# Transformer layers with gated mixing, feed-forward, attention and a 32-expert mixture

A Trainium2 kernel in raw Bass, and a series of changes to it. Each change is traced through the code, then its result is given.

The program appends instructions to five queues, one per engine, and emits them in a block; `Queue.op` adds one to its engine's semaphore and the ACT, DVE and POOL queues also wait for their own previous operation. SBUF buffers lie at fixed offsets, the weights queued by `plan` stream through a ring of five raw buffers under one DMA semaphore each, and matmul results pass through eight PSUM banks whose release tokens are kept in `ps_free`. Constants are packed into one DRAM array and loaded into `CST` by three DMAs under the semaphores `idn` and `cst`. In the expert stage every token gets a rank within each chosen expert; ranks below `CAP` take one of 32 slots per expert and run through `gather`, `gate_up`, `down` and `scatter`, four experts to a gather. Ranks from `CAP` on keep their weight in `WL`, which together with `FLAG` serves the path in `general`.

## The inputs

The reference program's inputs, by name, type and shape:

~~~text
x: float32 [1, 256, 1024]
p: float32 [1, 1, 256, 256]
g_mix_pre: float32 [1, 1024]
w_in: float32 [1, 1024, 8192]
w_sgu_s: float32 [1, 8, 128, 128]
b_sgu_s: float32 [1, 8, 128]
g_sgu_v: float32 [1, 1024]
b_sgu_v: float32 [1, 1024]
w_sgu_out: float32 [1, 1024, 1024]
w_dw: float32 [1, 31, 1, 1024]
b_dw: float32 [1, 1024]
g_conv_ln: float32 [1, 1024]
b_conv_ln: float32 [1, 1024]
w_conv_out: float32 [1, 1024, 1024]
w_pool: float32 [1, 4, 256, 256]
s_pool: float32 [1, 1024]
w_pool_out: float32 [1, 1024, 1024]
w_out: float32 [1, 1024, 1024]
g_mix_post: float32 [1, 1024]
g_ffn_pre: float32 [1, 1024]
w_ffn_in: float32 [1, 1024, 5632]
w_ffn_out: float32 [1, 2816, 1024]
g_ffn_post: float32 [1, 1024]
w_ple: float32 [1, 256, 1024]
w_ple_gate: float32 [1, 1024, 1024]
c_2: float32 [1, 1024]
w_ada_2: float32 [1, 1024, 6144]
b_ada_2: float32 [1, 6144]
g_mix_2: float32 [1, 1024]
w_in_2: float32 [1, 1024, 3072]
g_dil_out_2: float32 [1, 512]
g_sb_out_2: float32 [1, 512]
w_out_2: float32 [1, 1024, 1024]
g_ffn_2: float32 [1, 1024]
w_group_2: float32 [1, 1024, 4]
w_expert_2: float32 [1, 1024, 32]
w_gate_2: float32 [1, 32, 1024, 512]
w_up_2: float32 [1, 32, 1024, 512]
w_down_2: float32 [1, 32, 512, 1024]
g_final_2: float32 [1024]
~~~

## The kernel

This version passes the check below. Parts that the changes do not touch are left out, as marked.

~~~python
from contextlib import ExitStack
import numpy as np
import concourse.bass as bass
from concourse import mybir
F32 = mybir.dt.float32
F32R = mybir.dt.float32r
ALU = mybir.AluOpType
ACTF = mybir.ActivationFunctionType
AX = mybir.AxisListType.X
T = 256
D = 1024
NFF = 22
NE = 32
EPS = 1e-6
WIN = (2, 4, 8, 16)
NRAW = 5
CAP = 14
BIG = 1e30
def constants():
    p = np.arange(128)
    at, parts, n = {}, [], 0
    def put(name, a):
        nonlocal n
        a = np.asarray(a, np.float32).reshape(128, -1)
        at[name] = (n, a.shape[1])
        parts.append(a)
        n += a.shape[1]
    put("ident", np.eye(128))
    put("ones", np.ones((128, 128)))
    put("mean", np.full((128, 128), 1.0 / D))
    put("upto", p[:, None] >= p[None, :])
    put("before", p[:, None] < p[None, :])
    put("sgum", (p[:, None] // 64) <= (p[None, :] // 64))
    dist = np.concatenate([p[:, None] - p[None, :], p[:, None] + 128 - np.arange(256)[None, :]], 1)
    count = ((dist >= 0) & (dist <= 128)) * 1.0 + ((dist >= 0) & (dist % 4 == 0)) + ((dist >= 0) & (dist % 16 == 0))
    put("dist", np.where(count > 0, dist, 1e30))
    put("count", count)
    sb = np.concatenate([np.where(p[:, None] < p[None, :], 0.0, -BIG), np.zeros((128, 128)),
                         np.where(p[:, None] < p[None, :], 0.0, -BIG)], 1)
    put("sbneg", sb)
    put("invc", np.tile(np.stack([1.0 / np.minimum(np.arange(1, 17), w) for w in WIN]).reshape(1, -1), (128, 1)))
    put("eps", np.full((128, 1), EPS))
    put("one", np.ones((128, 1)))
    put("zero", np.zeros((128, 1)))
    put("iota", np.tile(np.arange(32)[None], (128, 1))); put("slot", np.tile(np.where(np.arange(32) < CAP, np.arange(32), -7)[None], (128, 1)))
    return np.concatenate(parts, 1), at
class Tok:
    def __init__(self, sem, val):
        self.sem, self.val = sem, val
def flat(waits):
    for w in waits:
        if isinstance(w, list):
            yield from flat(w)
        else:
            yield w
class Queue:
    def __init__(self, sem, chained):
        self.sem, self.chained, self.n, self.items, self.last = sem, chained, 0, [], None
    def op(self, fn, *waits):
        if self.chained and self.last:
            waits = (*waits, self.last)
        self.n += 1
        self.last = Tok(self.sem, self.n)
        self.items.append((fn, waits, (self.sem, 1)))
        return self.last
    def quiet(self, fn, *waits):
        self.items.append((fn, waits, None))
    def dma(self, dst, src, sem, *waits):
        self.items.append((lambda e: e.dma_start(dst, src), waits, (sem, 16)))
    def wait(self, *waits):
        self.items.append((None, waits, None))
    def emit(self, eng):
        seen = {}
        for fn, waits, inc in self.items:
            need = {}
            for w in flat(waits):
                if w is not None:
                    need[id(w.sem)] = max(need.get(id(w.sem), (0, None))[0], w.val), w.sem
            for key, (val, sem) in need.items():
# ... lines 80 to 87 left out
def program(nc, I, out, const_at):
    with ExitStack() as ctx:
        def sb(name, shape, dt=F32):
            return ctx.enter_context(nc.sbuf_tensor(name, shape, dt))
        def sem(name):
            return ctx.enter_context(nc.semaphore(name))
        PE, ACT, DVE, POOL, SP = (Queue(sem("s_" + n), n in ("act", "dve", "pool"))
                                  for n in ("pe", "act", "dve", "pool", "sp"))
        sems = {}
        def dsem(name):
            if name not in sems:
                sems[name] = [sem("d_" + name), 0]
            sems[name][1] += 16
            return sems[name][0]
        def dtok(name):
            return Tok(*sems[name])
        ps = [ctx.enter_context(nc.psum_tensor(f"ps{i}", [128, 512], F32)) for i in range(8)]
        ps_free = [[] for _ in range(8)]
        ps_next = [0]
        ps_held = set()
        def bank():
            i = ps_next[0]
            while i in ps_held:
                i = (i + 1) % 8
            ps_next[0] = (i + 1) % 8
            return i
        base = (nc.sbuf_base + 31) // 32 * 32
        def at(name, off, n, dt=F32, parts=128):
            assert base + 4 * (off + n) <= nc.sbuf_usable_end, (name, off, n)
            return nc.alloc_sbuf_tensor_at(name, [parts, n], dt, offset=base + 4 * off)[:, :]
        def cols(w, a, n):
            return w[:, a:a + n].rearrange("(k p) n -> p k n", p=128)
        def k8(t):
            return t.rearrange("p (k n) -> p k n", k=8)
        O_X, O_RAW, O_SPL, O_XA, O_XB, O_AR = 3456, 5504, 15744, 23936, 28032, 32128
        TOP = 53208
        cst_w = const_at["slot"][0] + const_at["slot"][1]
        CST = at("cst", 0, 2056)
        def c_(name):
            o, n = const_at[name]
            return CST[:, o:o + n]
        ident, ones, mean = c_("ident"), c_("ones"), c_("mean")
        X = at("X", O_X, 2048).rearrange("p (t n) -> p t n", t=2)
        COL = at("COL", 2056, 320)
        SM = at("SM", 2376, 640)
        RAW = [at(f"raw{i}", O_RAW + 2048 * i, 2048) for i in range(NRAW)]
        SPH = [at(f"sph{i}", O_SPL + 4096 * i, 2048, F32R) for i in range(2)]
        SPLO = [at(f"spl{i}", O_SPL + 4096 * i + 2048, 2048, F32R) for i in range(2)]
        XAH, XAL = (k8(at(n, O_XA + 2048 * i, 2048, F32R)) for i, n in enumerate(("xah", "xal")))
        XBH, XBL = (k8(at(n, O_XB + 2048 * i, 2048, F32R)) for i, n in enumerate(("xbh", "xbl")))
        XA, XB = (XAH, XAL), (XBH, XBL)
        sm_at = [0]
        def small(n):
            a = sm_at[0]
            sm_at[0] += n
            assert sm_at[0] <= 640
            return SM[:, a:a + n]
        names = [0]
        def ar(off, n, k=None):
            names[0] += 1
            v = at(f"ar{names[0]}", O_AR + off, n)
            return v if k is None else v.rearrange("p (k n) -> p k n", k=k)
        raw_sem = [sem(f"d_raw{i}") for i in range(NRAW)]
        raw_n = [0] * NRAW
        units, took, n_split = [], [0], [0]
        spl_free, spl_half = [[[], []], [[], []]], [None, None]
        class Unit:
            def __init__(self, pieces, half, lo):
                self.pieces, self.half, self.lo, self.freed = pieces, half, lo, []
        def by_columns(r, h):
            return k8(r)[:, :, 128 * h:128 * h + 128]
        def by_rows(r, h):
            return r[:, 1024 * h:1024 * h + 1024]
        def plan(pieces, half=by_columns, lo="pool"):
            units.append(Unit(pieces, half, lo))
        def load_all(a, b):
            for v in range(a, b):
                u = units[v]
                i = v % NRAW
                for view, src in u.pieces:
                    SP.dma(view(RAW[i]), src, raw_sem[i], units[v - NRAW].freed if v >= NRAW else None)
                    raw_n[i] += 16
                u.raw, u.tok = RAW[i], Tok(raw_sem[i], raw_n[i])
        def do_split(u):
# ... lines 172 to 177 left out
            for h in range(2):
                H, L, R = u.half(u.hi, h), u.half(u.lo_, h), u.half(u.raw, h)
# ... lines 180 to 184 left out
        def take():
            v = took[0]
            took[0] += 1
            do_split(units[v])
            for n in range(v + 1, min(v + 4, len(units))):
                if units[n].half:
                    do_split(units[n])
                    break
            return units[v]
        def done(u, h, tok):
            spl_free[u.i][h] = [tok]
        def whole(w, a, half=by_columns):
            plan([(k8, cols(w, a, 256))], half)
        def halves(w, a, b):
            plan([(lambda r: k8(r)[:, :, 0:128], cols(w, a, 128)), (lambda r: k8(r)[:, :, 128:256], cols(w, b, 128))])
# ... lines 200 to 203 left out
            whole(w_in, 1024 + 256 * n, by_rows)
        for a in [256 * n for n in range(4)] + [4096 + 256 * n for n in range(4)]:
            whole(w_in, a)
        for n in range(12):
            whole(w_in, 5120 + 256 * n)
        for n in range(4):
            whole(I["w_sgu_out"][0], 256 * n)
        plan([(lambda r: r.rearrange("p (g k n) -> p g k n", g=4, k=2),
               I["w_pool"][0].rearrange("g (k p) n -> p g k n", p=128))], None)
        for name, half in (("w_pool_out", by_columns), ("w_conv_out", by_columns), ("w_out", by_rows)):
            for n in range(4):
                whole(I[name][0], 256 * n, half)
        n_ada = 0
        for c in range(NFF):
            halves(w_ff, 128 * c, 2816 + 128 * c)
            if c % 3:
                plan([(k8, cols(w_ada, 256 * n_ada, 256))], None)
                n_ada += 1
        for c in range(11):
            if c:
                plan([(k8, cols(w_ada, 256 * n_ada, 256))], None)
                n_ada += 1
            plan([(lambda r: r.rearrange("p (k n) -> p k n", k=2),
                   I["w_ffn_out"][0][256 * c:256 * c + 256, :].rearrange("(k p) n -> p k n", p=128))], by_rows)
        plan([(lambda r: r.rearrange("p (k n) -> p k n", k=2), I["w_ple"][0].rearrange("(k p) n -> p k n", p=128))],
             by_rows)
        for n in range(4):
            whole(I["w_ple_gate"][0], 256 * n, by_rows)
        for a, half in ((1536, by_columns), (1792, by_columns), (2048, by_columns), (2304, by_columns),
                        (2560, by_rows), (2816, by_rows), (0, by_columns), (512, by_columns), (256, by_columns),
                        (768, by_columns), (1024, by_rows), (1280, by_rows)):
            whole(w2, a, half)
        for n in range(4):
            whole(I["w_out_2"][0], 256 * n, by_rows)
        e0 = const_at["eps"][0]
        SP.dma(X[:, 0, :], I["x"][0, 0:128, :], dsem("x"))
        SP.dma(CST[:, 0:128], I["cst"][:, 0:128], dsem("idn"))
        SP.dma(CST[:, e0:cst_w], I["cst"][:, e0:cst_w], dsem("idn"))
        SP.dma(X[:, 1, :], I["x"][0, 128:256, :], dsem("x"))
        rows = ar(10472, 384)
        row_at = {}
        r = 0
        for name, n in (("g_mix_pre", 8), ("b_dw", 8), ("g_conv_ln", 8), ("b_conv_ln", 8), ("s_pool", 8),
                        ("g_ffn_pre", 8), ("c_2", 8), ("g_mix_2", 8), ("g_dil_out_2", 4), ("g_sb_out_2", 4)):
            row_at[name] = r
            (POOL if r else ACT).dma(rows[r:r + n, 0:128], I[name][0].rearrange("(a b) -> a b", b=128), dsem("vecs" if r else "rows"))
            r += n
        NR = r
        wdw = I["w_dw"][0].rearrange("k o (c p) -> (k o c) p", p=128)
        for j in range(2):
            ACT.dma(rows[0:124, 128 + 128 * j:256 + 128 * j], wdw[124 * j:124 * j + 124, :], dsem("rows"))
        def col(name, k):
            a = row_at[name] + k
            return COL[:, a:a + 1]
        def tap(k, c):
            a = NR + k * 8 + c
            return COL[:, a:a + 1]
        idn, rws = dtok("idn"), [dtok("rows"), dtok("vecs")]
        load_all(0, 2)
        SP.wait(rws)
        load_all(2, 5)
        SP.dma(CST[:, 128:e0], I["cst"][:, 128:e0], dsem("cst"))
        cst = dtok("cst")
        load_all(5, len(units))
        def rstd(ss, scale, *waits):
            t = ACT.op(lambda e: e.activation(ss, ss, ACTF.Sqrt, bias=c_("eps"), scale=scale), idn, *waits)
            return DVE.op(lambda e: e.reciprocal(ss, ss), t)
        def norm_scaled(dst, tmp, *waits):
            ss = small(2)
            for tt in range(2):
                w = waits[0][tt] if isinstance(waits[0], list) else waits[0]
                t = ACT.op(lambda e, tt=tt: e.activation(tmp, X[:, tt, :], ACTF.Square, accum_out=ss[:, tt:tt + 1]),
                           w, *waits[1:])
            t = rstd(ss, 1.0 / D, t)
            a = ACT.op(lambda e: e.activation(dst[:, 1, :], X[:, 1, :], ACTF.Copy, scale=ss[:, 1:2]), t)
            t = DVE.op(lambda e: e.tensor_scalar(dst[:, 0, :], X[:, 0, :], ss[:, 0:1], None, ALU.mult), *waits[1:])
            return [a, t]
        def scale_of(ss, scale, dg, *waits):
            t = rstd(ss, scale, *waits)
            return DVE.op(lambda e: e.tensor_scalar(dg, ident, ss, None, ALU.mult), t)
        def norm_T(dg, tmp, dst, evac, xw, free, put=None, mid=None):
            ss = small(2)
            banks = [bank() for _ in range(4)]
            for tt in range(2):
                t = ACT.op(lambda e, tt=tt: e.activation(tmp[:, 0:1024], X[:, tt, :], ACTF.Square,
                                                         accum_out=ss[:, tt:tt + 1]), xw[tt], free)
                t = scale_of(ss[:, tt:tt + 1], 1.0 / D, dg[:, 128 * tt:128 * tt + 128], t)
                for k in range(8):
                    o = (k % 2) * 256 + tt * 128
                    p = PE.op(lambda e, b=banks[k // 2], o=o, k=k, tt=tt: e.matmul(
                        ps[b][:, o:o + 128], X[:, tt, k * 128:k * 128 + 128], dg[:, 128 * tt:128 * tt + 128],
                        start=True, stop=True), t, *ps_free[banks[k // 2]])
            if mid:
                mid()
            return [put(banks[n], 2 * n, p) if put else out_T(banks[n], dst, 2 * n, evac, p) for n in range(4)]
        def out_T(b, dst, k0, evac, t):
            hi, lo = dst
# ... lines 301 to 337 left out
        def split_operand(src, dst, k0, n, wait, *free):
            hi, lo = dst
            a = ACT.op(lambda e: e.activation(hi[:, k0:k0 + n, :], src, ACTF.Copy), wait, *free)
            return DVE.op(lambda e: e.tensor_tensor(lo[:, k0:k0 + n, :], src, hi[:, k0:k0 + n, :], ALU.subtract), a)
# ... lines 342 to 350 left out
        def fm_unit(xT, xw, on_bank):
            u = take()
            H, L = k8(u.hi), k8(u.lo_)
# ... lines 354 to 362 left out
        def tm_unit(xT, xw, outs, waits):
            u = take()
            H, L = k8(u.hi), k8(u.lo_)
# ... lines 366 to 376 left out
        def tm_pair(xT, xw):
            bb = [bank(), bank()]
            return bb, tm_unit(xT, xw, [ps[b][:, 0:256] for b in bb], [*ps_free[bb[0]], *ps_free[bb[1]]])
        def wide(xT, outs, waits, first, last):
            u = take()
            H, L = (v.rearrange("p (k n) -> p k n", k=2) for v in (u.hi, u.lo_))
# ... lines 383 to 390 left out
        def plain(xT, W, nk, tt, b, n, *waits):
            for k in range(nk):
                t = PE.op(lambda e, x=xT[:, k, tt * 128:tt * 128 + 128], w=W[:, k, :], k=k: e.matmul(
                    ps[b][:, 0:n], x, w, start=(k == 0), stop=(k == nk - 1)), *waits, *ps_free[b])
            return t
        def pair(b):
            return ps[b][:, :].rearrange("p (k n) -> p k n", k=2)
        def token_major(xT, xw):
            banks, toks = [bank() for _ in range(4)], [None] * 4
            for n in range(4):
                nn, h = n // 2, n % 2
                outs = [ps[banks[tt * 2 + nn]][:, h * 256:h * 256 + 256] for tt in range(2)]
                toks[nn], toks[2 + nn] = tm_unit(xT, xw, outs, [*ps_free[banks[nn]], *ps_free[banks[2 + nn]]])
            return banks, toks
# ... lines 405 to 425 left out
        G = ar(0, 6144, 24)
        CV = ar(6144, 8 * 286, 8)
        CVO = ar(8432, 2048, 8)
        U = ar(10480, 2048, 8)
        V = ar(12528, 2048, 2)
        ZP = ar(14576, 8 * 272, 8)
        ZC = ar(16752, 8 * 272, 8)
        TMP = ar(18928, 1024)
        TMP2 = ar(19952, 1024)
        ZB = ar(6144, 8 * 272, 8)
        GV, BV = ar(16752, 1024), ar(17776, 1024)
        WS, WST = ar(0, 1024), ar(1024, 1024)
        BSR = ar(2048, 1024)
        t_col = []
        def columns():
            b = bank()
            PE.quiet(lambda e: e.transpose(ps[b][:, 0:NR], rows[0:NR, 0:128], ident[0:NR, 0:NR]), idn, rws)
            PE.quiet(lambda e: e.transpose(ps[b][:, NR:NR + 124], rows[0:124, 128:256], ident[0:124, 0:124]))
            t = PE.op(lambda e: e.transpose(ps[b][:, NR + 124:NR + 248], rows[0:124, 256:384], ident[0:124, 0:124]))
            t_col.append(DVE.op(lambda e: e.tensor_copy(COL[:, 0:NR + 248], ps[b][:, 0:NR + 248]), t))
            ps_free[b] = [t_col[0]]
            do_split(units[0])
        hts = norm_T(V[:, 0, :], TMP, XA, lambda k: col("g_mix_pre", k), [dtok("x")] * 2, None, mid=columns)
        ACT.dma(WS.rearrange("p (h j) -> p h j", h=8), I["w_sgu_s"][0].rearrange("h i j -> i h j"), dsem("ws"))
        ACT.dma(BSR[0:1, :], I["b_sgu_s"].rearrange("a h i -> a (h i)"), dsem("ws"))
        ACT.dma(GV, I["g_sgu_v"][0].partition_broadcast(128), dsem("gv"))
        ACT.dma(BV, I["b_sgu_v"][0].partition_broadcast(128), dsem("gv"))
        mz = POOL.op(lambda e: e.memset(CV[:, :, 0:30], 0.0))
        mz2 = POOL.op(lambda e: e.memset(ZP[:, :, 0:16], 0.0))
        taps = []
        def conv(n):
            for _ in range(min(n, len(taps))):
                taps.pop(0)()
# ... lines 459 to 478 left out
        for q in (PE, DVE, ACT, POOL):
            q.wait(cst)
        for n in range(4):
            bb, ts = tm_pair(XA, hts)
# ... lines 483 to 489 left out
        def v_stats():
            for tt in range(2):
                for nn in range(2):
                    DVE.op(lambda e, tt=tt, nn=nn: e.bn_stats(st[:, (tt * 2 + nn) * 6:(tt * 2 + nn) * 6 + 6],
                                                              V[:, tt, nn * 512:nn * 512 + 512]), t_v)
                DVE.op(lambda e, tt=tt: e.bn_aggr(mv[:, 2 * tt:2 * tt + 2], st[:, tt * 12:tt * 12 + 12]))
        def v_norm():
            DVE.op(lambda e: e.reciprocal(rs, rs), t_vs)
            for tt in range(2):
                DVE.op(lambda e, tt=tt: e.tensor_scalar(V[:, tt, :], V[:, tt, :], mv[:, 2 * tt:2 * tt + 1],
                                                        mv[:, 2 * tt + 1:2 * tt + 2], ALU.subtract, ALU.mult))
                DVE.op(lambda e, tt=tt: e.tensor_tensor(V[:, tt, :], V[:, tt, :], GV, ALU.mult), dtok("gv"))
                DVE.op(lambda e, tt=tt: e.tensor_tensor(V[:, tt, :], V[:, tt, :], BV, ALU.add))
            return DVE.last
        for n in range(4):
# ... lines 505 to 510 left out
            elif n == 2:
                t_vs = ACT.op(lambda e: e.activation(rs, rs, ACTF.Sqrt, bias=c_("eps")), t_vs)
            elif n == 3:
                t_vn = v_norm()
        t_u = ACT.last
        for h0 in (0, 4):
# ... lines 517 to 521 left out
            a = DVE.op(lambda e, b=b, h0=h0: e.tensor_tensor(
                WST[:, h0 * 128:h0 * 128 + 512].rearrange("p (h i) -> p h i", h=4),
                ps[b][:, :].rearrange("p (h i) -> p h i", h=4),
                c_("sgum").unsqueeze(1).broadcast_to((128, 4, 128)), ALU.mult), t)
            ps_free[b] = [a]
        t_ws = a
# ... lines 528 to 549 left out
        def pool_sums():
            DVE.op(lambda e: e.tensor_tensor(ZB[:, :, 1:272], ZP[:, :, 1:272], ZP[:, :, 0:271], ALU.add), t_z, t_vn)
            DVE.op(lambda e: e.tensor_tensor(ZC[:, 2:8, 3:272], ZB[:, 2:8, 3:272], ZB[:, 2:8, 1:270], ALU.add))
            DVE.op(lambda e: e.tensor_tensor(ZB[:, 4:8, 7:272], ZC[:, 4:8, 7:272], ZC[:, 4:8, 3:268], ALU.add))
            DVE.op(lambda e: e.tensor_tensor(ZC[:, 6:8, 15:272], ZB[:, 6:8, 15:272], ZB[:, 6:8, 7:264], ALU.add))
        def pool_means():
            o = const_at["invc"][0]
            for g, (S_, w) in enumerate(zip((ZB, ZC, ZB, ZC), WIN)):
                k = 2 * g
                inv = CST[:, o + 16 * g:o + 16 * g + 16].unsqueeze(1).broadcast_to((128, 2, 16))
                DVE.op(lambda e, S_=S_, k=k, inv=inv: e.tensor_tensor(S_[:, k:k + 2, 16:32], S_[:, k:k + 2, 16:32],
                                                                      inv, ALU.mult))
# ... lines 562 to 567 left out
        def channel_mean(src, wait):
            b = bank()
            for c in range(8):
                t = PE.op(lambda e, c=c, b=b: e.matmul(ps[b][:, 0:256], mean, src[:, c, :], start=(c == 0),
                                                       stop=(c == 7)), wait, *ps_free[b])
            return b, t
        SQ = ar(12528, 2048, 8)
        RS = TMP2[:, 0:256]
        t_cs = []
        def silu(c0):
            for c in (c0, c0 + 1):
                a = ACT.op(lambda e, c=c: e.activation(CVO[:, c, :], CVO[:, c, :], ACTF.Silu,
                                                       bias=col("b_conv_ln", c), scale=col("g_conv_ln", c)), t_cn)
            t_cs.append(a)
        for n in range(12):
# ... lines 583 to 589 left out
            elif n == 7:
                bm, t = channel_mean(CVO, t_cv)
                t_cc = DVE.op(lambda e, b=bm: e.tensor_tensor(
                    CVO, CVO, ps[b][:, 0:256].unsqueeze(1).broadcast_to((128, 8, 256)), ALU.subtract), t)
                ps_free[bm] = [t_cc]
            elif n == 8:
# ... lines 596 to 599 left out
            elif n == 10:
                t = ACT.op(lambda e, b=bm: e.activation(RS, ps[b][:, 0:256], ACTF.Sqrt, bias=c_("eps")), t_var)
                ps_free[bm] = [t]
                DVE.op(lambda e: e.reciprocal(RS, RS), t)
                t_cn = DVE.op(lambda e: e.tensor_tensor(CVO, CVO, RS.unsqueeze(1).broadcast_to((128, 8, 256)),
                                                        ALU.mult))
        t_g = ACT.last
# ... lines 607 to 627 left out
        WP = u.raw.rearrange("p (g k n) -> p g k n", g=4, k=2)
        PM = ZC[:, :, 0:256]
# ... lines 630 to 647 left out
        GR = ar(10480, 1024)
        ACT.dma(GR, I["g_mix_post"][0].partition_broadcast(128), dsem("gmp"), t_bra)
        banks, toks = token_major(XA, merged)
        t_x1 = post_norm(banks, toks, GR, dtok("gmp"), TMP)
        hts = norm_T(V[:, 0, :], TMP2, XB, lambda k: col("g_ffn_pre", k), t_x1, t_pm[3])
        t_end1 = [PE.last, DVE.last, ACT.last]
        ADA = ar(0, 6144)
        GR2 = ar(17408, 1024)
        FF = [at(f"ff{p}", O_AR + 6144 + 5632 * p, NFF * 256, F32R).rearrange("p (k n) -> p k n", k=NFF)
              for p in range(2)]
        TMPF = ar(18432, 1024)
        ACT.dma(GR2, I["g_ffn_post"][0].partition_broadcast(128), dsem("gfp"), t_end1)
        cond = small(8)
        t_c = ACT.op(lambda e: e.activation(cond, COL[:, row_at["c_2"]:row_at["c_2"] + 8], ACTF.Silu))
        t_az = POOL.op(lambda e: e.memset(ADA, 0.0), t_end1)
        ACT.dma(ADA[0:1, :], I["b_ada_2"], dsem("ada"), t_az)
        def ada(m):
            u = take()
            for k in range(8):
                a = DVE.op(lambda e, u=u, k=k, m=m: e.scalar_tensor_tensor(
                    out=ADA[:, 256 * m:256 * m + 256], in0=k8(u.raw)[:, k, :], scalar=cond[:, k:k + 1],
                    in1=ADA[:, 256 * m:256 * m + 256], op0=ALU.mult, op1=ALU.add), u.tok, t_c, dtok("ada"))
            u.freed.append(a)
            return a
# ... lines 672 to 689 left out
        PR = ar(19456, 512, 2)
        PT = tuple(at(f"pt{p}", O_AR + 19968 + 512 * p, 512, F32R).rearrange("p (k n) -> p k n", k=2)
                   for p in range(2))
        ACT.dma(PR, I["p"][0, 0].rearrange("(t p) d -> p t d", p=128), dsem("p"), t_end1)
        banks = [bank() for _ in range(4)]
        ps_held.update(banks)
# ... lines 696 to 724 left out
        MC = small(16)
# ... lines 726 to 735 left out
        MR = ADA[:, 2048:6144].rearrange("p (k n) -> p k n", k=4)
        QK = [ar(6144 + 1024 * n, 1024, 4) for n in range(4)]
        VV = [ar(10240 + 1024 * n, 1024, 2) for n in range(2)]
        TMPA = ar(12288, 1024)
        L4 = [ar(13312 + 1536 * n, 1536, 4) for n in range(4)]
        DG = ar(13312, 256)
        HF = ar(15360, 2048, 8)
        OD, OS = ar(0, 1024, 2), ar(1024, 1024, 2)
        def modulated(b, k0, p):
            for k in range(k0, k0 + 2):
                a = DVE.op(lambda e, k=k, v=ps[b][:, (k - k0) * 256:(k - k0) * 256 + 256]: e.tensor_scalar(
                    HF[:, k, :], v, MC[:, 8 + k:9 + k], MC[:, k:k + 1], ALU.mult, ALU.add), p)
            ps_free[b] = [a]
            return split_operand(HF[:, k0:k0 + 2, :], XB, k0, 2, a)
        hts = norm_T(DG, TMPA, None, None, [t_x3] * 2, [PE.last, DVE.last], modulated)
        t_mr = [None] * 4
        def spread(n):
            for j in (2 * n, 2 * n + 1):
                b = bank()
                v = ADA[:, 2048 + 512 * j:2560 + 512 * j]
                t = PE.op(lambda e, b=b, v=v: e.matmul(ps[b][:, :], ones, v, start=True, stop=True), *ps_free[b],
                          t_ada)
                ps_free[b] = [ACT.op(lambda e, b=b, v=v: e.activation(v, ps[b][:, :], ACTF.Copy), t)]
            t_mr[n] = ACT.last
        t_in = [DVE.last, ACT.last, PE.last]
        t_qk = {}
        def qk(kind, n):
            dst = QK[("qd", "kd", "qs", "ks").index(kind)]
            fm_unit(XB, hts, lambda b, t: [ACT.op(lambda e: e.activation(
                dst[:, 2 * n:2 * n + 2, :], pair(b), ACTF.Copy), t, t_in)])
            t_qk[kind, n] = ACT.last
        def vv(kind, n):
            dst = VV[("vd", "vs").index(kind)]
            bb, ts = tm_pair(XB, hts)
            for tt in range(2):
                ps_free[bb[tt]] = [ACT.op(lambda e, b=bb[tt], tt=tt: e.activation(
                    dst[:, tt, 256 * n:256 * n + 256], ps[b][:, 0:256], ACTF.Copy), ts[tt], t_in)]
            t_qk[kind, n] = ACT.last
        def head(n, h):
            return QK[n][64 * (h % 2):64 * (h % 2) + 64, h // 2, :]
        before, upto = c_("before"), c_("upto")
        S = {}
        def sb_scores(g):
            LA, LB = L4[2 * g], L4[2 * g + 1]
# ... lines 780 to 791 left out
            ACT.op(lambda e: e.activation(LB, LB, ACTF.Exp, scale=-1.0))
            a = ACT.op(lambda e: e.activation(LB, LB, ACTF.Ln, bias=c_("one")))
            DVE.op(lambda e: e.scalar_tensor_tensor(out=LB, in0=LA, scalar=0.0, in1=LB, op0=ALU.max, op1=ALU.add), a)
            for o in (0, 256):
                t = DVE.op(lambda e, o=o: e.tensor_tensor(
                    LB[:, :, o:o + 128], LB[:, :, o:o + 128], before.unsqueeze(1).broadcast_to((128, 4, 128)),
                    ALU.mult))
            S["sb", g] = t
        def sb_sums(g):
            LA, LB = L4[2 * g], L4[2 * g + 1]
# ... lines 802 to 814 left out
            t = DVE.op(lambda e: e.scalar_tensor_tensor(
                out=LA, in0=LA, scalar=0.0, in1=c_("sbneg").unsqueeze(1).broadcast_to((128, 4, 384)),
                op0=ALU.min, op1=ALU.add))
            S["sw", g] = ACT.op(lambda e: e.activation(LA, LA, ACTF.Exp), t)
# ... lines 819 to 831 left out
        def sb_values(g):
            b0, b1, t = values(L4[2 * g], VV[1], g, [S["sw", g], t_qk["vs", g]])
            for tt, b in ((0, b0), (1, b1)):
                ps_free[b] = [DVE.op(lambda e, tt=tt, b=b: e.tensor_copy(
                    OS[:, tt, g * 256:g * 256 + 256], ps[b][:, 0:256]), t, t_mcp)]
            S["sv", g] = t
        mx, den = small(16), small(16)
        mx3, den3 = (v.rearrange("p (t h) -> p t h", t=2) for v in (mx, den))
        def di_scores(g):
            LC, hg = L4[2 * g], 4 * g
            for h in range(4 * g, 4 * g + 4):
# ... lines 843 to 849 left out
                a = DVE.op(lambda e, b=b, h=h, slope=slope: e.scalar_tensor_tensor(
                    out=LC[:, h % 4, :], in0=c_("dist"), scalar=-8.0 * slope, in1=ps[b][:, 0:384],
                    op0=ALU.mult, op1=ALU.add), t, S["sv", g])
                ps_free[b] = [a]
# ... lines 854 to 861 left out
            S["lc", g] = DVE.op(lambda e: e.tensor_tensor(
                LC, LC, c_("count").unsqueeze(1).broadcast_to((128, 4, 384)), ALU.mult), a)
            DVE.op(lambda e: e.reduce_sum(den3[:, 0, hg:hg + 4], LC[:, :, 0:128], AX))
            DVE.op(lambda e: e.reduce_sum(den3[:, 1, hg:hg + 4], LC[:, :, 128:384], AX))
            DVE.op(lambda e: e.reciprocal(den3[:, :, hg:hg + 4], den3[:, :, hg:hg + 4]))
        def di_turn(g):
            LC, LP = L4[2 * g], L4[2 * g + 1]
# ... lines 869 to 876 left out
        def di_values(g):
            b0, b1, t = values(L4[2 * g + 1], VV[0], g, [S["lp", g], t_qk["vd", g]])
            for tt, b in ((0, b0), (1, b1)):
                ps_free[b] = [DVE.op(lambda e, tt=tt, b=b: e.tensor_tensor(
                    OD[:, tt, g * 256:g * 256 + 256].rearrange("p (h c) -> p h c", h=4),
                    ps[b][:, 0:256].rearrange("p (h c) -> p h c", h=4),
                    den3[:, tt, 4 * g:4 * g + 4].unsqueeze(2).broadcast_to((128, 4, 64)), ALU.mult), t, t_mcp)]
        qk("qs", 0), qk("qs", 1), qk("ks", 0), qk("ks", 1)
        sb_scores(0)
# ... lines 886 to 912 left out
        DGA = ar(8192, 512, 4)
        t = DVE.op(lambda e: e.tensor_tensor(DGA, ident.unsqueeze(1).broadcast_to((128, 4, 128)),
                                             ss.unsqueeze(2).broadcast_to((128, 4, 128)), ALU.mult), t)
        t_at, t_atd = PE.last, t
        spread(1)
        spread(2)
        GFI = ar(6144, 1024)
        GF2 = ar(7168, 1024)
        ACT.dma(GF2, I["g_ffn_2"][0].partition_broadcast(128), dsem("gf2"), t_at, t_atd)
        ACT.dma(GFI, I["g_final_2"].partition_broadcast(128), dsem("gfi"), t_at, t_atd)
        mts = []
        for k0 in range(0, 8, 2):
# ... lines 925 to 937 left out
        TMPX = at("tmp4", O_XB, 1024)
        TMPY = at("tmp5", O_XB + 1024, 512)
# ... lines 940 to 951 left out
        WR = ar(0, 8 * 36, 8)
        ACT.dma(WR[:, :, 0:4], I["w_group_2"][0].rearrange("(k p) n -> p k n", p=128), dsem("wr"), t_ot)
        ACT.dma(WR[:, :, 4:36], I["w_expert_2"][0].rearrange("(k p) n -> p k n", p=128), dsem("wr"), t_ot)
        H2 = at("h2", O_SPL + 6144, 2048).rearrange("p (t n) -> p t n", t=2)
        HT = k8(at("ht", O_XA, 2048))
        SLOT = ([at(f"slot{n}", TOP - 12288 + 4096 * n, 4096) for n in range(3)] +
                [at(f"slot{n + 3}", O_RAW + 4096 * n, 4096) for n in range(4)])
        lasts = [u for u in units[-NRAW:]]
        before_slot = [[t_at, t_atd]] * 3 + [[f for u in lasts for f in u.freed] + [t_w2o]] * 4
# ... lines 961 to 963 left out
        def stream(*pieces):
            i, n = n_slots[0] % 7, n_slots[0] // 7
            n_slots[0] += 1
            assert len(pieces) == 1
            for view, src in pieces:
                SP.dma(view(SLOT[i]), src, slot_sem[i], slot_free[i])
            return i, Tok(slot_sem[i], 16 * (n + 1))
        sh = small(2)
# ... lines 972 to 981 left out
        RT = at("RT", 3016, 72).rearrange("p (t n) -> p t n", t=2)
# ... lines 983 to 987 left out
        GE, G1 = small(8).rearrange("p (t g) -> p t g", t=2), small(8).rearrange("p (t g) -> p t g", t=2)
        iota = c_("iota")
        gl = RT[:, :, 0:4]
        def bc(v, n):
            return v.unsqueeze(2).broadcast_to((128, 2, n))
        def first_max(vals, n, mx_, hot, tmp):
            ix = small(2)
            io = iota[:, 0:n].unsqueeze(1).broadcast_to((128, 2, n))
            DVE.op(lambda e: e.reduce_max(mx_, vals, AX))
            DVE.op(lambda e: e.tensor_tensor(tmp, vals, bc(mx_, n), ALU.is_lt))
            DVE.op(lambda e: e.scalar_tensor_tensor(out=tmp, in0=tmp, scalar=64.0, in1=io, op0=ALU.mult, op1=ALU.add))
            DVE.op(lambda e: e.tensor_reduce(ix, tmp, AX, ALU.min))
            return DVE.op(lambda e: e.tensor_tensor(hot, io, bc(ix, n), ALU.is_equal))
        first_max(gl, 4, gm, G1, GE)
        DVE.op(lambda e: e.tensor_tensor(GE, gl, bc(gm, 4), ALU.subtract))
# ... lines 1003 to 1022 left out
        WC = at("WC", 3088, 64).rearrange("p (t n) -> p t n", t=2)
# ... lines 1024 to 1026 left out
        AS, RK, WL = (at(n, 3152 + 64 * i, 64).rearrange("p (t n) -> p t n", t=2)
                      for i, n in enumerate(("AS", "RK", "WL")))
        t_as = DVE.op(lambda e: e.tensor_tensor(AS[:, :, :], hot1, hot2, ALU.add))
        b = bank()
        before, ones = c_("before"), c_("ones")
        PE.quiet(lambda e, b=b: e.matmul(ps[b][:, 0:32], before, AS[:, 0, :], start=True, stop=True), t_as,
                 *ps_free[b])
        PE.quiet(lambda e, b=b: e.matmul(ps[b][:, 32:64], ones, AS[:, 0, :], start=True, stop=False))
        t = PE.op(lambda e, b=b: e.matmul(ps[b][:, 32:64], before, AS[:, 1, :], start=False, stop=True))
        t = DVE.op(lambda e, b=b: e.scalar_tensor_tensor(
            out=RK[:, :, :], in0=ps[b][:, 0:64].rearrange("p (t n) -> p t n", t=2), scalar=1.0, in1=AS[:, :, :],
            op0=ALU.add, op1=ALU.mult), t)
        ps_free[b] = [t]
        t_rk = DVE.op(lambda e: e.tensor_scalar(RK[:, :, :], RK[:, :, :], 1.0, None, ALU.subtract))
        over, left = small(1), small(1)
        DVE.op(lambda e: e.tensor_scalar(WL[:, :, :], RK[:, :, :], float(CAP), None, ALU.is_ge))
        t = DVE.op(lambda e: e.tensor_reduce(over, WL[:, :, :].rearrange("p t n -> p (t n)"), AX, ALU.max))
        b = bank()
        t = PE.op(lambda e, b=b: e.matmul(ps[b][:, 0:1], ones, over, start=True, stop=True), t, *ps_free[b])
        t = DVE.op(lambda e, b=b: e.tensor_scalar(left, ps[b][:, 0:1], 1.0, None, ALU.min), t)
        ps_free[b] = [t]
        FLAG = at("FLAG", 3344, 1, mybir.dt.int32)
        DVE.op(lambda e: e.tensor_copy(FLAG[:, :], left))
        t_wl = DVE.op(lambda e: e.tensor_tensor(WL[:, :, :], WL[:, :, :], WC[:, :, :], ALU.mult))
        SE = [ar(288 + 256 * n, 256) for n in range(2)]
        SW = [ar(800 + 1024 * n, 1024) for n in range(2)]
        SWT = [ar(2848 + 256 * n, 256) for n in range(2)]
        HS = [ar(3360 + 256 * n, 256) for n in range(2)]
        HE = [ar(3872 + 128 * n, 128) for n in range(2)]
        XG = [k8(at(f"xg{n}", O_XA + 2048 + 1024 * n, 1024)) for n in range(2)]
        YP = [at(f"yp{n}", O_XA + 4096 + 1024 * n, 1024) for n in range(2)]
        Y = at("y", O_XA + 6144, 2048).rearrange("p (t n) -> p t n", t=2)
        yb = [bank() for _ in range(4)]
        yfree = [w for b in yb for w in ps_free[b]]
        ps_held.update(yb)
        sw_free = [None, None]
        xg_free = [None, None]
        xg_tok, sw_tok = [None, None], [None, None]
        state = {}
        def gather(g):
            n = g % 2
            io = c_("slot").unsqueeze(1).broadcast_to((128, 4, 32))
            for tt in range(2):
                v = SE[n][:, tt * 128:tt * 128 + 128].rearrange("p (x s) -> p x s", x=4)
                r = RK[:, tt, 4 * g:4 * g + 4].unsqueeze(2).broadcast_to((128, 4, 32))
                t = DVE.op(lambda e, v=v, r=r, io=io: e.tensor_tensor(v, r, io, ALU.is_equal), t_rk, xg_free[n])
            for tt in range(2):
                v = SE[n][:, tt * 128:tt * 128 + 128].rearrange("p (x s) -> p x s", x=4)
                v = v.unsqueeze(2).broadcast_to((128, 4, 4, 32))
                u = SW[n][:, tt * 512:tt * 512 + 512].rearrange("p (x q s) -> p x q s", x=4, q=4)
                r = WC[:, tt, 4 * g:4 * g + 4].unsqueeze(2).unsqueeze(3).broadcast_to((128, 4, 4, 32))
                sw_tok[n] = DVE.op(lambda e, v=v, r=r, u=u: e.tensor_tensor(u, v, r, ALU.mult), sw_free[n])
            done = []
            for k0 in (0, 4):
                b = bank()
                for k in range(k0, k0 + 4):
                    for tt in range(2):
                        p = PE.op(lambda e, b=b, k=k, k0=k0, tt=tt, n=n: e.matmul(
                            ps[b][:, (k - k0) * 128:(k - k0) * 128 + 128], H2[:, tt, k * 128:k * 128 + 128],
                            SE[n][:, tt * 128:tt * 128 + 128], start=(tt == 0), stop=(tt == 1)), t, *ps_free[b])
                v = ps[b][:, :].rearrange("p (k n) -> p k n", k=4)
                d = XG[n][:, k0:k0 + 4, :]
                if k0:
                    c = DVE.op(lambda e, v=v, d=d: e.tensor_copy(d, v), p)
                else:
                    c = ACT.op(lambda e, v=v, d=d: e.activation(d, v, ACTF.Copy), p, xg_free[n])
                ps_free[b] = [c]
                done.append(c)
            xg_tok[n] = done
        def gate_up(x):
            n = (x // 4) % 2
            ig, tg = stream((k8, cols(I["w_gate_2"][0, x], 0, 512)))
            iu, tu = stream((k8, cols(I["w_up_2"][0, x], 0, 512)))
            b = bank()
            for k in range(8):
                for q in range(4):
# ... lines 1103 to 1141 left out
        def down(x):
            i, td = stream((lambda r: r.rearrange("p (k n) -> p k n", k=4),
                            I["w_down_2"][0, x].rearrange("(k p) n -> p k n", p=128)))
            W = SLOT[i].rearrange("p (k n) -> p k n", k=4)
# ... lines 1146 to 1161 left out
        def scatter(x):
            for tt in range(2):
                for nn in range(2):
                    t = PE.op(lambda e, tt=tt, nn=nn, x=x: e.matmul(
                        ps[yb[tt * 2 + nn]][:, :], SWT[x % 2][:, tt * 128:tt * 128 + 128],
                        YP[x % 2][:, nn * 512:nn * 512 + 512], start=(x == 0), stop=(x == NE - 1)),
                        state["SWT", x], state["YP", x, 0], state["YP", x, 1], *yfree)
            state["SC", x] = t
# ... lines 1170 to 1184 left out
        def emit_all():
            with nc.Block() as block:
                block.sync(SP.emit)
                block.gpsimd(POOL.emit)
                block.scalar(ACT.emit)
                block.vector(DVE.emit)
                block.tensor(PE.emit)
            for q in (SP, POOL, ACT, DVE, PE):
                q.items = []
        emit_all()
# ... lines 1195 to 1200 left out
        for tt in range(2):
            tg = DVE.op(lambda e, tt=tt: e.tensor_tensor(H2[:, tt, :], H2[:, tt, :], GFI, ALU.mult), dtok("gfi"), *t)
        SP.dma(out[0].rearrange("(t p) d -> p t d", p=128), H2, dsem("out"), tg)
        SP.wait(dtok("out"))
        emit_all()
def general(nc, ctx, I, flag, HT, Y, WL, ring, ps, room):
    TMP, HH = room
    names = ("gpe", "gact", "gdve", "dg", "du", "dd")
    s_pe, s_act, s_dve, s_g, s_u, s_d = sems = [ctx.enter_context(nc.semaphore(n)) for n in names]
    G, U = (ring[n].rearrange("p (k n) -> p k n", k=8) for n in (0, 1))
    W = ring[2].rearrange("p (k n) -> p k n", k=4)
# ... lines 1212 to 1215 left out
                def _(eng):
                    for dst, name, s in ((G, "w_gate_2", s_g), (U, "w_up_2", s_u), (W, "w_down_2", s_d)):
                        eng.dma_start(dst, I[name][0, bass.ds(x, 1)].rearrange("a (k p) n -> p (a k) n", p=128))\
                           .then_inc(s, 16)
# ... lines 1220 to 1237 left out
                def _(eng):
                    for f in range(4):
                        eng.wait_ge(s_pe, f + 1)
                        eng.activation(TMP[:, f * 256:f * 256 + 256], ps[f][:, 0:256], ACTF.Silu).then_inc(s_act, 1)
# ... lines 1242 to 1255 left out
_INS = ["x", "p", "g_mix_pre", "w_in", "w_sgu_s", "b_sgu_s", "g_sgu_v", "b_sgu_v", "w_sgu_out", "w_dw", "b_dw",
# ... lines 1257 to 1260 left out
def kernel(**inputs):
# ... lines 1262 to 1265 left out
    for name in _INS:
        a = np.ascontiguousarray(inputs[name])
        arrays[f"in_{name}"] = a
        I[name] = nc.dram_tensor(f"in_{name}", a.shape, mybir.dt.from_np(a.dtype), kind="ExternalInput").ap()
    cst, at = constants()
    arrays["in_cst"] = cst
    I["cst"] = nc.dram_tensor("in_cst", cst.shape, F32, kind="ExternalInput").ap()
    out = nc.dram_tensor("out_0", (1, T, D), F32, kind="ExternalOutput").ap()
# ... lines 1274 to 1277 left out
~~~

## The check

Each version is built for the chip and then run in the instruction-level simulator with its race detector on. The run must end, and the outputs must be finite and agree with the reference within bounds. A version can fail by a data race (a PSUM bank conflict among them), a semaphore race, a deadlock, NaN or inf, wrong values, a read of memory that it has not written, or a refusal by the build. The simulator fills memory that was never written with NaN and refuses most reads of bytes that still belong to an earlier tile.

## Change 1, to the kernel above

~~~diff
--- before.py
+++ after.py
@@ -14,7 +14,7 @@
 EPS = 1e-6
 WIN = (2, 4, 8, 16)
 NRAW = 5
-CAP = 14
+CAP = 32
 BIG = 1e30
 def constants():
     p = np.arange(128)
@@ -42,7 +42,7 @@
     put("eps", np.full((128, 1), EPS))
     put("one", np.ones((128, 1)))
     put("zero", np.zeros((128, 1)))
-    put("iota", np.tile(np.arange(32)[None], (128, 1))); put("slot", np.tile(np.where(np.arange(32) < CAP, np.arange(32), -7)[None], (128, 1)))
+    put("iota", np.tile(np.arange(32)[None], (128, 1)))
     return np.concatenate(parts, 1), at
 class Tok:
     def __init__(self, sem, val):
@@ -121,7 +121,7 @@
             return t.rearrange("p (k n) -> p k n", k=8)
         O_X, O_RAW, O_SPL, O_XA, O_XB, O_AR = 3456, 5504, 15744, 23936, 28032, 32128
         TOP = 53208
-        cst_w = const_at["slot"][0] + const_at["slot"][1]
+        cst_w = const_at["iota"][0] + const_at["iota"][1]
         CST = at("cst", 0, 2056)
         def c_(name):
             o, n = const_at[name]
@@ -235,10 +235,9 @@
             whole(w2, a, half)
         for n in range(4):
             whole(I["w_out_2"][0], 256 * n, by_rows)
-        e0 = const_at["eps"][0]
         SP.dma(X[:, 0, :], I["x"][0, 0:128, :], dsem("x"))
         SP.dma(CST[:, 0:128], I["cst"][:, 0:128], dsem("idn"))
-        SP.dma(CST[:, e0:cst_w], I["cst"][:, e0:cst_w], dsem("idn"))
+        SP.dma(CST[:, cst_w - 64:cst_w], I["cst"][:, cst_w - 64:cst_w], dsem("idn"))
         SP.dma(X[:, 1, :], I["x"][0, 128:256, :], dsem("x"))
         rows = ar(10472, 384)
         row_at = {}
@@ -262,7 +261,7 @@
         load_all(0, 2)
         SP.wait(rws)
         load_all(2, 5)
-        SP.dma(CST[:, 128:e0], I["cst"][:, 128:e0], dsem("cst"))
+        SP.dma(CST[:, 128:cst_w - 64], I["cst"][:, 128:cst_w - 64], dsem("cst"))
         cst = dtok("cst")
         load_all(5, len(units))
         def rstd(ss, scale, *waits):
@@ -1065,7 +1064,7 @@
         state = {}
         def gather(g):
             n = g % 2
-            io = c_("slot").unsqueeze(1).broadcast_to((128, 4, 32))
+            io = iota.unsqueeze(1).broadcast_to((128, 4, 32))
             for tt in range(2):
                 v = SE[n][:, tt * 128:tt * 128 + 128].rearrange("p (x s) -> p x s", x=4)
                 r = RK[:, tt, 4 * g:4 * g + 4].unsqueeze(2).broadcast_to((128, 4, 32))
~~~

The change sets `CAP` to 32, removes the `slot` constant so that `gather` compares `RK` with `iota`, and moves the split between the `idn` and `cst` loads of `CST` to 64 columns before the end of `iota`. Two things are to be checked: whether every `CST` column is loaded before its first reader under the semaphore awaited, and whether `SE` and `WL` together cover each routed token exactly once.

`iota` occupies columns 1987:2019, so `cst_w - 64` is 1955. The loads write 0:128 and 1955:2019 under `idn` and 128:1955 under `cst`, which is 0:2019 with each column once. `dtok("idn")` is taken after two loads, so it awaits 32, the full count of both. `ident`, `eps`, `one` and `iota` lie in the `idn` ranges. Only `invc`, at 1920:1984, straddles the split. Its reader `pool_means` is defined below `q.wait(cst)`, so its DVE instructions are queued after that wait. DVE has by then also waited, in `rstd`, for an ACT operation that awaits `idn`. Both parts have landed. The printed readers of 128:1920 are queued after `q.wait(cst)` too.

`RK` is the rank plus one, times `AS`, minus one: the rank for a chosen expert and -1 otherwise. `SE` is one where `RK` equals an entry of `iota`, 0 to 31, which -1 never does. `WL` keeps the weight from `WC` where `RK` is at least 32.0. Ranks 0 to 31 are therefore in `SE` alone, and ranks from 32 in `WL` alone.

Verdict: it passes the check.

Result: the version passed the check.

## Change 2, to the kernel above

~~~diff
--- before.py
+++ after.py
@@ -121,7 +121,7 @@
             return t.rearrange("p (k n) -> p k n", k=8)
         O_X, O_RAW, O_SPL, O_XA, O_XB, O_AR = 3456, 5504, 15744, 23936, 28032, 32128
         TOP = 53208
-        cst_w = const_at["slot"][0] + const_at["slot"][1]
+        cst_w = const_at["iota"][0] + const_at["iota"][1]
         CST = at("cst", 0, 2056)
         def c_(name):
             o, n = const_at[name]
~~~

The change computes `cst_w` from the end of the `iota` constant instead of the end of `slot`, while `constants` and `gather` stay as they are. Two things are to be checked: whether every column that `c_("slot")` returns to `gather` has been written in `CST`, and whether the `idn` load up to `cst_w` still covers `eps`, `one`, `zero` and `iota`.

`constants` puts `eps` at column 1984, `one` at 1985, `zero` at 1986, `iota` at 1987:2019 and `slot` at 2019:2051. `cst_w` is now 2019. The three loads of `CST` therefore write 0:128, `e0:cst_w` as 1984:2019, and `128:e0` as 128:1984. Together they end at column 2019. `const_at` still gives `slot` its offset 2019, so `c_("slot")` returns `CST[:, 2019:2051]`, inside the 2056 columns allocated but outside all three loads.

The first `is_equal` in `gather` compares `RK` with `io`, which is that view. It waits for `t_rk` and `xg_free[n]`, but no wait can help, since no load carries those 32 columns. The instruction reads `CST` where nothing was written. The compare would use undefined values, so `SE` could not be relied on to mark slots.

The second place holds: 1984:2019 contains `eps`, `one`, `zero` and all of `iota`, and `idn` still counts two loads, 32. The break is in `slot` alone.

Verdict: it reads memory that it has not written, or goes out of bounds.

Result: the version read memory that it had not written, or went out of bounds.

~~~text
RuntimeError: Attempt to read data for sbuf tensor cst_49 (id: 6) accessed memory that's uninitialized
~~~

## Change 3, on top of change 1

~~~diff
--- before.py
+++ after.py
@@ -14,7 +14,7 @@
 EPS = 1e-6
 WIN = (2, 4, 8, 16)
 NRAW = 5
-CAP = 32
+CAP = 14
 BIG = 1e30
 def constants():
     p = np.arange(128)
~~~

The change lowers `CAP` from 32 to 14 in the version whose `gather` compares `RK` with `iota` over 32 slots. Two things are to be checked: whether a token whose rank `WL` passes to `general` is left out of `SE` and so counted once, and whether `FLAG` is set whenever some rank has no slot in `SE`.

`gather` sets `SE` to one where `RK` equals an entry of `iota`, and `iota` holds 0 to 31 whatever `CAP` is. `WL` is formed by `is_ge` against `float(CAP)`, now 14.0, and then multiplied by `WC`. A token of rank 14 to 31 thus has a column in `SE` and a weight in `SW`, and it also keeps its full weight in `WL`, which goes to `general`.

Such ranks must occur. `AS` adds the two picks `hot1` and `hot2` for each of 256 tokens, which makes 512 assignments over 32 experts. Fourteen per expert would hold 448, so at least 64 have rank 14 or more. The average is 16, so some expert has at least 16 tokens, and its ranks 14 and 15 stand in both.

`FLAG` itself holds: a rank without a slot is at least 32, hence at least 14, so `over` and then `left` become one. The flag thus opens `general` for the doubled ranks too, and their expert outputs enter the sum twice.

Verdict: it gives wrong values.

Result: the version gave wrong values.

~~~text
output 0 (1, 256, 1024): relative error 5.993e-02 (under 2e-2 is asked for); farthest at (0, 177, 16): -7.410242557525635 for -3.113677501678467
~~~
